# A change to a kernel

A Trainium2 kernel in raw Bass. Each change is traced through the code before it is run; then its result is given, and at the end why.

## The inputs

From the reference program:

~~~python
D_MODEL = 1024
BATCH = 1
SEQ = 512
DEPTH = 1
DEC_BATCH = 8
DEC_SEQ = 4
PAST_LEN = 2048
PAGE_SIZE = 128
D_MIX = D_MODEL
NSA_WIDTH = D_MIX // 2
GM_WIDTH = D_MIX - NSA_WIDTH
HEAD_DIM = 64
N_HEADS = NSA_WIDTH // HEAD_DIM
N_KV = 2
HPG = N_HEADS // N_KV
KV_WIDTH = N_KV * HEAD_DIM
L_BLK = 64
N_SEL = 16
WINDOW = 512
WIN_QBLK = 128
SEL_QBLK = 16
CMP_HIDDEN = 2 * HEAD_DIM
GM_DIM = 64
GM_GROUPS = GM_WIDTH // GM_DIM
CHUNK = 128
N_EGROUPS = 4
EXPERTS_PER_GROUP = 4
N_EXPERTS = N_EGROUPS * EXPERTS_PER_GROUP
TOP_K = 2
EXPERT_HIDDEN = 512
N_PROJ = NSA_WIDTH + 6 * KV_WIDTH + 3 * N_HEADS + 2 * GM_WIDTH
EPS = 1e-6
NEG_INF = -1e30
kernel_name = 'hymba_gmlp_nsa_hmoe_step'
~~~

The reference program's inputs, by name, type and shape:

~~~text
x_prompt: float32 [1, 512, 1024]
x_sample: float32 [8, 4, 1024]
cache_cmp_kv: float32 [1, 160, 128, 2, 2, 64]
cache_sel_kv: float32 [1, 160, 128, 2, 2, 64]
state_win_kv: float32 [1, 8, 512, 2, 2, 64]
page_table: int32 [8, 16]
norm1_g: float32 [1, 1024]
w_in: float32 [1, 1024, 2328]
pe_cmp: float32 [1, 2, 64, 64]
w_cmp1: float32 [1, 2, 4096, 128]
w_cmp2: float32 [1, 2, 128, 64]
gm_ln_g: float32 [1, 8, 64]
gm_ln_b: float32 [1, 8, 64]
w_spatial: float32 [1, 8, 128, 128]
b_spatial: float32 [1, 8, 128]
out_norm_g: float32 [1, 1024]
w_out: float32 [1, 1024, 1024]
norm2_g: float32 [1, 1024]
w_router_group: float32 [1, 1024, 4]
b_router_group: float32 [1, 4]
w_router_expert: float32 [1, 1024, 16]
b_router_expert: float32 [1, 16]
w_gate_e: float32 [1, 16, 1024, 512]
w_up_e: float32 [1, 16, 1024, 512]
w_down_e: float32 [1, 16, 512, 1024]
final_norm_g: float32 [1024]
~~~

## The kernel

This version passes the check below. Parts that the changes do not touch are left out, as marked.

~~~python
from contextlib import ExitStack
import numpy as np
import concourse.bass as bass
from concourse import mybir
F32 = mybir.dt.float32
I32 = mybir.dt.int32
U32 = mybir.dt.uint32
ALU = mybir.AluOpType
ACT = mybir.ActivationFunctionType
AX = mybir.AxisListType.X
P = 128
D = 1024
KD = D // P
SEQ = 512
NB, NT = 8, 4
NS = NB * NT
TOK = SEQ + NS
PT = SEQ // P
TILES = PT + 1
ROWS = [P] * PT + [NS]
# ... lines 21 to 28 left out
W = 512
# ... lines 30 to 39 left out
E, EH = 16, 512
FE = EH // P
CAP = 128
PASSES = -(-TOK // CAP)
# ... lines 44 to 47 left out
SLOT = 4096
# ... lines 49 to 119 left out
    earlier = (i[None, :] < i[:, None]).astype(np.float32).reshape(1, -1)
    return c, alibi, np.repeat(earlier, P, 0)
def hybrid_layer(nc, t, o):
    scratch_h2 = nc.dram_tensor("h2_rows", (TOK, D), F32, kind="Internal").ap()
    scratch_x3 = nc.dram_tensor("x3_rows", (TOK + CAP, D), F32, kind="Internal").ap()
    with ExitStack() as ctx:
# ... lines 126 to 128 left out
        def sem(name):
            if name not in sems:
                sems[name] = ctx.enter_context(nc.semaphore(name))
            return sems[name]
        ring = sb("ring", [P, 6, SLOT])
        xr = sb("xr", [P, 5120])
        qT = sb("qT", [P, HPG, TOK])
        ksT = sb("ksT", [P, TOK])
        kwT = sb("kwT", [P, TOK])
        kvn = sb("kvn", [P, TILES, W])
        ugr = sb("ugr", [P, TILES * W])
        vnr = sb("vnr", [P, TILES * W])
        tabs = sb("tabs", [P, 4096])
# ... lines 142 to 147 left out
        vcp = sb("vcp", [P, W])
# ... lines 149 to 152 left out
        pages = sb("pages", [1, P], I32)
        small = sb("small", [P, 160])
        osm = sb("osm", [P, 2, HD])
        rt = sb("rt", [P, 512])
        ints = sb("ints", [P, 96], I32)
        slots = qbd[:, :, :].rearrange("p b n -> p (b n)")
        slot_tokens = slots[:, 0:PASSES * E].bitcast(I32)
        slot_w = slots[:, PASSES * E:2 * PASSES * E]
        slot_row = kcs[:, 0:CAP]
        slot_row_i = kcs[:, P:P + CAP].bitcast(I32)
# ... lines 163 to 167 left out
        pb = [ctx.enter_context(nc.psum_tensor(f"pb{i}", [P, 512], F32)) for i in range(8)]
        ident = cst[:, C_ID:C_ID + P]
        ones = cst[:, C_ONE:C_ONE + P]
        xT = xr[:, 0:KD * TOK].rearrange("p (k n) -> p k n", k=KD)
        sq = [(ugr, vnr)[k // 4][:, (k % 4) * TOK:(k % 4 + 1) * TOK] for k in range(KD)]
# ... lines 173 to 178 left out
        w1 = ring[:, 0:2, :].rearrange("p s (l h) -> p s l h", h=P)
        hc = work[:, 0:1024].rearrange("p (c n) -> p c n", c=2)
        xp = ring[:, 4, 0:1024].rearrange("p (i c l n) -> p c i l n", i=PT, c=2, l=32)
# ... lines 182 to 185 left out
        lng = tabs[:, 0:512]
        lnb = tabs[:, 512:1024]
        wst = tabs[:, 1024:2048].rearrange("p (g n) -> p g n", g=GM)
        lsq = tabs[:, 2048:2560]
        wss = tabs[0:NS, 2560:2816].rearrange("p (g n) -> p g n", g=GM)
        bst = tabs[:, 2816:2824]
        bss = tabs[0:NS, 2824:2832]
        lst = tabs[:, 2832:2872]
# ... lines 194 to 201 left out
        prob = [tabs[:, 1024 * k:1024 * (k + 1)].rearrange("p (g n) -> p g n", g=G) for k in range(3)]
        pts = [xr[:, 3072 + 1024 * k:4096 + 1024 * k].rearrange("p (g n) -> p g n", g=G) for k in range(2)]
        xc = rt[:, 224:352]
        distance = tabs[:, 3072:3584]
        oT = tabs[:, 3584:4096]
        pcT = [rt[:, 0:128], oT[:, 0:128]]
        mixT = [work[:, 1024 * k:1024 * (k + 1)].rearrange("p (c n) -> p c n", c=KD) for k in range(2)]
        x2 = xr[:, :].rearrange("p (i n) -> p i n", i=TILES)
        g2 = tabs[:, 0:1024]
        h2 = [tabs[:, 1024 * (1 + k):1024 * (2 + k)] for k in range(2)]
        h2T = tabs[:, 3072:4096].rearrange("p (c n) -> p c n", c=KD)
        wr = work[:, 2048:2208].rearrange("p (c n) -> p c n", c=KD)
        br = work[:, 2208:2228]
        xe = [ugr[:, 1024 * k:1024 * (k + 1)] for k in range(2)]
        xeT = [vnr[:, 1024 * k:1024 * (k + 1)].rearrange("p (c n) -> p c n", c=KD) for k in range(2)]
        kvf = kvn[:, :, :].rearrange("p i n -> p (i n)")
        ye = [kvf[:, 1024 * k:1024 * (k + 1)] for k in range(2)]
        qf = qT[:, :, :].rearrange("p i n -> p (i n)")
# ... lines 220 to 226 stand in the diff
        def expert_units(b, first, eng, last, ahead=None):
            def unit(e, half, par):
                return e, b * E + e, par, b * (E // 2) + half
            def turn(*u):
                if ahead is not None:
                    ahead(*unit(*u))
            turn(0, 0, 0)
            first(*unit(0, 0, 0))
            turn(1, 0, 1)
            first(*unit(1, 0, 1))
            turn(2, 1, 0)
            last(*unit(0, 0, 0))
            first(*unit(2, 1, 0))
            turn(3, 1, 1)
            last(*unit(1, 0, 1))
            with eng.Fori(1, E // 2 - 1) as m:
                first(*unit(2 * m + 1, m, 1))
                turn(2 * m + 2, m + 1, 0)
                last(*unit(2 * m, m, 0))
# ... lines 246 to 253 stand in the diff
        def page_numbers(eng, first):
            return [eng.value_load(pages[0:1, first + j:first + j + 1], min_val=0, max_val=NPOOL - 1) for j in range(PAGES)]
        def load_pages(eng, numbers, table, dst, name, part=slice(0, 256)):
            for j, page in enumerate(numbers):
                eng.dma_start(dst[:, 256 * j + part.start:256 * j + part.stop],
# ... lines 259 to 279 left out
        def _(sp):
            def load(dst, src, name):
                sp.dma_start(dst, src).then_inc(sem(name), 16)
            def w_in(nb):
                a, b = CUT[nb]
                dst = ring[:, WIN_SLOT[nb], WIN_AT[nb]:WIN_AT[nb] + KD * (b - a)].rearrange("p (k n) -> p k n", k=KD)
                load(dst, t["w_in"][:, a:b].rearrange("(k p) n -> p k n", p=P), "ring_in%d" % WIN_SLOT[nb])
            cmp_dst = ring[:, 2:4, :].rearrange("p s n -> p (s n)")
            load(vec[:, 0:KD], t["g1"], "g1_in")
            a, b = CUT[BLK_Q]
            wv = ring[:, WIN_SLOT[BLK_Q], 0:KD * (b - a)].rearrange("p (k n) -> p k n", k=KD)
            for h in range(0, KD, KD // 2):
                load(xr[:, h * TOK:(h + KD // 2) * TOK], t["xT"][:, h * TOK:(h + KD // 2) * TOK], "x_in%d" % (h > 0))
# ... lines 293 to 298 left out
            load(ring[:, 0:2, :], t["w1"], "w1_in")
# ... lines 300 to 304 left out
            load(tabs[:, 1024:2048], t["ws_t"], "gm_in")
            load(tabs[0:NS, 2560:2816], t["ws_s"], "gm_in")
# ... lines 307 to 324 left out
            def state(hf):
                load(ring[:, STATE_SLOT[hf], :].rearrange("p (q n) -> p q n", q=HALF),
                     t["win"][hf * HALF:(hf + 1) * HALF].rearrange("q p n -> p q n"),
                     "ring_in%d" % STATE_SLOT[hf])
            def selected(hf, part=slice(0, 256), held=None):
                for q in range(0, HALF, 2):
                    load_pages(sp, held[q] if hf else page_numbers(sp, PAGES * q), t["sel_pages"], ring[:, SEL_SLOT[q], :],
                               "sel_in%d" % q, part)
            wo = ring[:, 4:6, :].rearrange("p s n -> p (s n)").rearrange("p (k n) -> p k n", k=KD)
# ... lines 334 to 337 left out
            def x_rows(i, name):
                load(x2[0:ROWS[i], i, :], t["x"][i * P:i * P + ROWS[i], :], name)
# ... lines 340 to 401 left out
            for i in range(TILES):
                sp.wait_ge(sem("out_ready"), i + 1)
                dst = o[0][i * P:(i + 1) * P, :] if i < PT else o[1]
                sp.dma_start(dst, x2[0:ROWS[i], i, :]).then_inc(sem("stored"), 16)
            sp.wait_ge(sem("stored"), 16 * TILES)
        @block.tensor
        def _(te):
            def mm(out, lhsT, rhs, start=True, stop=True):
                return nc.tensor.matmul(out, lhsT, rhs, start=start, stop=stop)
# ... lines 411 to 416 left out
            def compress(s):
                last = s == 3
# ... lines 419 to 449 left out
            def project(n):
# ... lines 451 to 456 left out
                bank = bank_of(n)
# ... lines 458 to 472 left out
            def turned(n):
# ... lines 474 to 479 left out
                bank = pb[4 + t % 2]
# ... lines 481 to 744 left out
            def out_product(i):
# ... lines 746 to 757 left out
                for n in range(2):
# ... lines 759 to 761 left out
                    for k in range(KD):
                        ins = mm(pb[4 + j % 3][0:ROWS[i], :], mixT[i % 2][:, k, 0:ROWS[i]],
                                 wo[:, k, W * n:W * n + W], k == 0, k == KD - 1)
                    ins.then_inc(sem("out_mm"), 1)
            def turn_normed(i):
                rows = ROWS[i]
# ... lines 768 to 774 left out
            def router(i):
                rows = ROWS[i]
# ... lines 777 to 780 left out
                for k in range(KD):
                    ins = mm(pb[7][0:rows, 0:20], h2T[:, k, 0:rows], wr[:, k, :], k == 0, k == KD - 1)
# ... lines 783 to 796 left out
            mm(pb[6][:, 0:TILES * E], cst[:, C_TRI:C_TRI + P], oh[:, :, :], True, False)
            for j in range(PT):
                ins = mm(pb[6][:, E * (j + 1):TILES * E], ones, oh[:, j:j + 1, :].to_broadcast([P, PT - j, E]),
                         False, j == PT - 1)
            ins.then_inc(sem("pos_mm"), 1)
            for j in range(PT):
                mm(pb[7][:, 0:E], ones, oh[:, j, :], j == 0, False)
            mm(pb[7][:, 0:E], ones[0:NS, :], oh[0:NS, PT, :], False, True).then_inc(sem("pos_mm"), 1)
            def slot_table(b):
                for i in range(TILES):
                    te.wait_ge(sem("in_slot"), TILES * b + i + 1)
                    for k in range(2):
                        ins = mm(pb[6][0:CAP, 128:128 + 2 * E], in_slot[0:ROWS[i], i, k, 0:CAP],
                                 slot_of[0:ROWS[i], k, i, :, :], i == 0 and k == 0, i == PT and k == 1)
                ins.then_inc(sem("slot_mm"), 1)
            slot_table(0)
            def rows_turned(e, n, par, turn):
                te.wait_ge(sem("xe_in%d" % par), 16 * (turn + 1))
                after(te, "xt_ready", 2 * n)
                for k in range(KD):
                    ins = nc.tensor.transpose(pb[k // 4][:, P * (k % 4):P * (k % 4) + CAP],
                                              xe[par][0:CAP, P * k:P * k + P], ident[0:CAP, 0:CAP])
                ins.then_inc(sem("xt_mm"), 1)
            def gate_up(e, n, par, turn):
                te.wait_ge(sem("xt_ready"), 2 * n + 2)
                after(te, "h_ready", n)
                for slots, bank, weights, done in ((WG, 2, "wg_in", "g_mm"), (WU, 3, "wu_in", "u_mm")):
                    te.wait_ge(sem(weights + "%d" % par), 16 * (turn + 1))
                    wv = ring[:, slots[par], :].rearrange("p (k f) -> p k f", k=KD)
                    for f in range(FE):
                        for k in range(KD):
                            ins = mm(pb[bank][:, CAP * f:CAP * f + CAP], wv[:, k, P * f:P * f + P],
                                     xeT[par][:, k, 0:CAP], k == 0, k == KD - 1)
                    ins.then_inc(sem(done), 1)
            def down(e, n, par, turn):
                te.wait_ge(sem("h_ready"), n + 1)
                te.wait_ge(sem("wd_in%d" % par), 16 * (turn + 1))
                after(te, "y_out0", n - 1)
                after(te, "y_out1", n - 1)
                wv = ring[:, WD[par], :].rearrange("p (f n) -> p f n", f=FE)
                for c in range(2):
                    for f in range(FE):
                        ins = mm(pb[4 + 2 * par + c][0:CAP, :], he[par][:, f, 0:CAP], wv[:, f, W * c:W * c + W], f == 0, f == FE - 1)
# ... lines 840 to 842 left out
            more = te.value_load(ints[0:1, 80:81], min_val=0, max_val=1)
            with te.If(more != 0):
                te.wait_ge(sem("y_out0"), E)
                te.wait_ge(sem("y_out1"), E)
                for b in range(1, PASSES):
                    slot_table(b)
# ... lines 849 to 854 stand in the diff
            for k in range(KD):
                if k % (KD // 2) == 0:
                    act.wait_ge(sem("x_in%d" % (k > 0)), 16)
                A(sq[k], xT[:, k, :], ACT.Square).then_inc(sem("sq_ready"), 1)
            act.wait_ge(sem("recip"), 1)
            A(rtok, rtok, ACT.Sqrt).then_inc(sem("rstd"), 1)
            def compress(s):
                for c in range(2):
                    act.wait_ge(sem("cmp_mm"), 2 * s + c + 1)
                    bank = pb[6 + c]
                    if c == 0:
                        A(hc[:, c, P * s:P * s + P], bank[:, 0:128], ACT.Gelu_apprx_tanh,
                          bias=peb[:, c:c + 1]).then_inc(sem("hc_ready"), 1)
                        continue
                    for b in range(2):
                        at = P * s + 64 * b
                        ins = A(hc[:, c, at:at + 64].rearrange("p (g j n) -> p j g n", g=G, n=2),
                                bank[:, 64 * b:64 * b + 64].rearrange("p (j g n) -> p j g n", g=G, n=2),
                                ACT.Gelu_apprx_tanh, bias=peb[:, c:c + 1])
                    ins.then_inc(sem("hc_ready"), 1)
            def samples_projected(nb, n, bank):
# ... lines 876 to 880 left out
                for j in range(4):
                    r = slice(NS * j, NS * j + NS)
                    if nb >= BLK_V:
                        ins = A((vn, ug)[nb - BLK_V][0:NS, PT, P * j:P * j + P], bank[r, 0:P], ACT.Gelu_apprx_tanh,
                                scale=rtok[r, PT:TILES])
                    elif nb == BLK_Q:
                        g, h = j // 2, 2 * (j % 2)
                        ins = A(stg[0:NS, n % 2, :].rearrange("p (h g d) -> p g h d", h=HPG, g=G)[:, g, h:h + 2],
                                bank[r, 0:P].rearrange("p (h d) -> p h d", h=2), ACT.Copy, scale=rsq[r, PT:TILES])
                    elif nb == BLK_KC:
                        dst = stk[0:NS, 0, P * j:P * j + P] if j < 2 else kvn[0:NS, PT, P * (j - 2):P * (j - 1)]
                        ins = A(dst, bank[r, 0:P], ACT.Copy, scale=rtok[r, PT:TILES])
                    else:
                        keys = min(70 * j + 70, 256) - 70 * j
                        ins = A(kvn[0:NS, PT, 256 + 70 * j:256 + 70 * j + keys], bank[r, 0:keys], ACT.Copy,
                                scale=rtok[r, PT:TILES])
                        if j == 3:
                            ins = A(gates[0:NS, PT, :], bank[r, keys:70], ACT.Copy, scale=rtok[r, PT:TILES])
                ins.then_inc(sem("proj_out"), 1)
            def projected(n):
                nb, i = divmod(n, TILES)
                rows = ROWS[i]
                act.wait_ge(sem("proj_done"), n + 1)
                bank = bank_of(n)
                if i == PT:
                    samples_projected(nb, n, bank)
                elif nb >= BLK_V:
                    A((vn, ug)[nb - BLK_V][0:rows, i, :], bank[0:rows, :], ACT.Gelu_apprx_tanh, scale=rtok[0:rows, i:i + 1]).then_inc(sem("proj_out"), 1)
                elif nb == BLK_Q:
                    if i >= 2:
                        act.wait_ge(sem("turned"), i - 1)
                    for g in range(G):
                        ins = A(stg[0:rows, n % 2, :].rearrange("p (h g d) -> p g h d", h=HPG, g=G)[:, g],
                                bank[0:rows, :].rearrange("p (g h d) -> p g h d", h=HPG, g=G)[:, g],
                                ACT.Copy, scale=rsq[0:rows, i:i + 1])
                    ins.then_inc(sem("proj_out"), 1)
                elif nb == BLK_KC:
                    if i == 0:
                        act.wait_ge(sem("turned"), TILES)
                    A(stk[0:rows, i % 4, :], bank[0:rows, 0:256], ACT.Copy, scale=rtok[0:rows, i:i + 1])
                    A(kvn[0:rows, i, 0:256], bank[0:rows, 256:512], ACT.Copy, scale=rtok[0:rows, i:i + 1]).then_inc(sem("proj_out"), 1)
                else:
                    A(kvn[0:rows, i, 256:512], bank[0:rows, 0:256], ACT.Copy, scale=rtok[0:rows, i:i + 1])
                    A(gates[0:rows, i, :], bank[0:rows, 256:280], ACT.Copy, scale=rtok[0:rows, i:i + 1]).then_inc(sem("proj_out"), 1)
# ... lines 925 to 927 left out
            def compressed_weights(hf):
                act.wait_ge(sem("cmp_biased"), hf + 1)
                A(small[:, 96:128], small[:, 96:128], ACT.Exp, scale=-1.0, bias=small[:, 128:129],
                  accum_out=small[:, 131:132]).then_inc(sem("pc_exp"), 1)
            def window_weights(hf):
                act.wait_ge(sem("win_biased"), hf + 1)
                A(pwin, pwin, ACT.Exp, scale=-1.0, bias=small[:, 130:131],
                  accum_out=small[:, 133:134]).then_inc(sem("pw_ready"), 1)
# ... lines 936 to 939 left out
            def selected_weights(hf):
                act.wait_ge(sem("sel_low"), hf + 1)
                A(psel, psel, ACT.Exp, scale=-1.0, bias=small[:, 129:130],
                  accum_out=small[:, 132:133]).then_inc(sem("ps_ready"), 1)
# ... lines 944 to 962 left out
            def compressed_exp(c):
                act.wait_ge(sem("pcx_ready"), c + 1)
                A(xc, xc, ACT.Exp, scale=-1.0).then_inc(sem("pce_ready"), 1)
# ... lines 966 to 969 left out
            def exponentials(s):
# ... lines 971 to 976 left out
                for h in hs:
                    for g in range(G):
# ... lines 979 to 981 left out
                        A(v, v, ACT.Exp, scale=-1.0, bias=rt[:, 160 + u % 32:161 + u % 32],
                          accum_out=rt[:, total:total + 1]).then_inc(sem("probs"), 1)
# ... lines 984 to 1009 left out
            A(gates[:, :, :], gates[:, :, :], ACT.Exp, scale=-1.0).then_inc(sem("gate_exp"), 1)
# ... lines 1011 to 1014 left out
            A(lst, lst, ACT.Sqrt).then_inc(sem("rstd"), 1)
# ... lines 1016 to 1035 left out
            for i in range(TILES):
                after(act, "mix_sq", i)
                A(ov[0:ROWS[i], i, :], ug[0:ROWS[i], i, :], ACT.Square,
                  accum_out=rt[0:ROWS[i], 362 + i:363 + i]).then_inc(sem("mix_sq"), 1)
# ... lines 1040 to 1056 left out
            for i in range(TILES):
                if i == PT:
                    act.wait_ge(sem("osamp_mm"), 1)
                    nc.scalar.copy(ov[0:NS, PT, :], pb[0][0:NS, :]).then_inc(sem("osamp_out"), 1)
                    act.wait_ge(sem("osamp_out"), 1)
                act.wait_ge(sem("mix_sq"), TILES + i)
                A(work[0:ROWS[i], 2560:3072], ov[0:ROWS[i], i, :], ACT.Square,
                  accum_out=rt[0:ROWS[i], 367 + i:368 + i]).then_inc(sem("mix_sq"), 1)
            act.wait_ge(sem("recip"), 3)
            A(rt[:, 362:372], rt[:, 362:372], ACT.Sqrt).then_inc(sem("rstd"), 1)
            def mixed(i):
# ... lines 1068 to 1070 left out
                for k in range(KD):
                    A(mixT[i % 2][:, k, 0:ROWS[i]], pb[k // 4][:, P * (k % 4):P * (k % 4) + ROWS[i]],
                      ACT.Copy, scale=vec[:, KD + k:KD + k + 1]).then_inc(sem("mixT_ready"), 1)
            def norm_of(i):
                for n in range(2):
                    act.wait_ge(sem("x2_ready"), 2 * i + n + 1)
                    after(act, "x2_sq", 2 * i + n)
                    A(work[0:ROWS[i], 2560:3072], x2[0:ROWS[i], i, W * n:W * n + W], ACT.Square,
                      accum_out=small[0:ROWS[i], 16 + 2 * i + n:17 + 2 * i + n]).then_inc(sem("x2_sq"), 1)
                act.wait_ge(sem("recip"), 4 + i)
                A(small[:, 48 + i:49 + i], small[:, 48 + i:49 + i], ACT.Sqrt).then_inc(sem("rstd"), 1)
            def rows_turned(i):
                act.wait_ge(sem("h2_turned"), i + 1)
                after(act, "logit_mm", i)
                nc.scalar.copy(h2T[:, 0:4, 0:ROWS[i]],
                               pb[2][:, :].rearrange("p (k n) -> p k n", k=4)[:, :, 0:ROWS[i]]).then_inc(sem("h2T_ready"), 1)
# ... lines 1087 to 1094 left out
            A(rt[:, 220:240], rt[:, 220:240], ACT.Exp).then_inc(sem("rt_exp"), 1)
            act.wait_ge(sem("rt_shifted"), 2)
            A(rt[:, 260:265], rt[:, 260:265], ACT.Exp).then_inc(sem("rt_exp"), 1)
            def rows_out(n):
                par = n % 2
                act.wait_ge(sem("xt_mm"), n + 1)
                after(act, "u_mm", n - 1)
                nc.scalar.copy(xeT[par][:, 0:4, 0:CAP], pb[0][:, :].rearrange("p (k n) -> p k n", k=4)[:, :, 0:CAP]
                               ).then_inc(sem("xt_ready"), 1)
            def silu(n):
                par = n % 2
                act.wait_ge(sem("g_mm"), n + 1)
                after(act, "h_ready", n - 1)
# ... lines 1108 to 1123 stand in the diff
            act.wait_ge(sem("flag_ready"), 1)
            more = act.value_load(ints[0:1, 80:81], min_val=0, max_val=1)
            with act.If(more != 0):
                act.wait_ge(sem("slots_ready"), 2 * PASSES)
                for b in range(1, PASSES):
# ... lines 1129 to 1137 stand in the diff
        @block.vector
        def _(dve):
            V = nc.vector
            chain = [0]
            def link(ins):
                chain[0] += 1
                ins.then_inc(sem("dve_step"), 1)
                dve.wait_ge(sem("dve_step"), chain[0])
# ... lines 1146 to 1153 left out
            for k in range(1, KD):
                link(V.tensor_tensor(sq[0], sq[0], sq[k], ALU.add))
            dve.sem_inc(sem("ss_ready"), 1)
            dve.wait_ge(sem("rs_mm"), 1)
            link(V.tensor_scalar(rtok, pb[6][:, 0:TILES], 1.0 / D, EPS, ALU.mult, ALU.add))
# ... lines 1159 to 1162 left out
            def position_bias():
                dve.wait_ge(sem("pe_in"), 48)
                dve.wait_ge(sem("w1_in"), 16)
                for l in range(32):
                    for c in range(2):
                        if l == 0:
                            ins = V.tensor_scalar(pacc[:, c, :], w1[:, c, l, :], pe[:, c, l:l + 1], None, ALU.mult)
                        else:
                            ins = V.scalar_tensor_tensor(out=pacc[:, c, :], in0=w1[:, c, l, :], scalar=pe[:, c, l:l + 1],
                                                         in1=pacc[:, c, :], op0=ALU.mult, op1=ALU.add)
                    link(ins)
                dve.sem_inc(sem("pacc_ready"), 1)
            def turned(t):
                nb, i = divmod(t + BLK_Q * TILES, TILES)
                rows = ROWS[i]
                dve.wait_ge(sem("turned"), t + 1)
                bank = pb[4 + t % 2]
                if nb == BLK_Q:
                    ins = V.tensor_tensor(qT[:, :, i * P:i * P + rows],
                                          bank[:, :].rearrange("p (h n) -> p h n", h=HPG)[:, :, 0:rows],
                                          cst[:, C_QF:C_QF + HPG][:, :, None].to_broadcast([P, HPG, rows]), ALU.mult)
                elif nb == BLK_KC:
                    if i < PT:
                        for c in range(2):
                            src = bank[:, 128 * c:128 * c + 128].rearrange("p (b l q) -> p q l b", b=2, q=2)
# ... lines 1188 to 1191 left out
                    ins = V.tensor_copy(ksT[:, i * P:i * P + rows], bank[:, 256:256 + rows])
                else:
                    ins = V.tensor_copy(kwT[:, i * P:i * P + rows], bank[:, 128 * 0:rows])
                ins.then_inc(sem("turn_out"), 1)
                if t == TILES - 1:
                    dve.wait_ge(sem("turn_out"), TILES)
                    for g in range(G):
                        ins = V.tensor_tensor(
                            qbd[64 * g:64 * g + 64, :, 16 * g:16 * g + 16].rearrange("p b (h n) -> p b h n", h=HPG),
                            qT[64 * g:64 * g + 64, :, SEQ:TOK].rearrange("p h (b n) -> p b h n", b=NB),
# ... lines 1202 to 1212 left out
            link(V.tensor_scalar(gall, gall, 1.0, None, ALU.add))
# ... lines 1214 to 1218 left out
            V.tensor_tensor(wss, wss, cst[0:NS, C_WS:C_WS + NS][:, None, :].to_broadcast([NS, GM, NS]), ALU.mult
# ... lines 1220 to 1307 left out
            def sampled_values(hf):
# ... lines 1309 to 1318 left out
                V.scalar_tensor_tensor(out=osm[:, hf, :], in0=sacc[:, 64:128], scalar=cst[:, C_GM + 1:C_GM + 2],
                                       in1=osm[:, hf, :], op0=ALU.mult, op1=ALU.add).then_inc(sem("samp_o"), 1)
# ... lines 1321 to 1377 left out
            def combine(pair):
# ... lines 1379 to 1392 left out
                V.tensor_tensor(ov[:, i, :], ov[:, i, :], scaled, ALU.add).then_inc(sem("combined"), 1)
# ... lines 1394 to 1433 left out
            rs = rt[:, 362:372]
            link(V.tensor_scalar(rs, rs, 1.0 / W, EPS, ALU.mult, ALU.add))
            V.reciprocal(rs, rs).then_inc(sem("recip"), 1)
# ... lines 1437 to 1449 left out
            dve.wait_ge(sem("iota"), 2)
# ... lines 1451 to 1455 left out
            def residual(i):
# ... lines 1457 to 1472 left out
                rs = small[:, 48 + i:49 + i]
                link(V.tensor_tensor(rs, small[:, 16 + 2 * i:17 + 2 * i], small[:, 17 + 2 * i:18 + 2 * i], ALU.add))
                link(V.tensor_scalar(rs, rs, 1.0 / D, EPS, ALU.mult, ALU.add))
                V.reciprocal(rs, rs).then_inc(sem("recip"), 1)
# ... lines 1477 to 1517 left out
            nowhere = work[0:CAP, 1920:1920 + E]
            def first_of(x, top, index, tmp, dst):
                n = tmp.shape[2]
                link(V.tensor_tensor(tmp, x, b3(top, n), ALU.not_equal))
                link(V.scalar_tensor_tensor(out=tmp, in0=tmp, scalar=64.0, in1=index, op0=ALU.mult, op1=ALU.add))
                link(V.tensor_reduce(first, tmp, AX, ALU.min))
                link(V.tensor_tensor(dst, tmp, b3(first, n), ALU.is_equal))
# ... lines 1525 to 1527 left out
            link(V.tensor_scalar(ohg, ohg, -1.0, BIG, ALU.add, ALU.mult))
            link(V.tensor_tensor(le.rearrange("p i (g e) -> p i g e", g=4), lg[:, :, 4:20].rearrange("p i (g e) -> p i g e", g=4),
                                 ohg[:, :, :, None].to_broadcast([P, TILES, 4, 4]), ALU.add))
            link(V.tensor_reduce(top1, le, AX, ALU.max))
            first_of(le, top1, i16, tmp16, both(ohs)[:, 0])
            link(V.scalar_tensor_tensor(out=le, in0=both(ohs)[:, 0], scalar=-2 * BIG, in1=le, op0=ALU.mult, op1=ALU.add))
            link(V.tensor_reduce(top2, le, AX, ALU.max))
            first_of(le, top2, i16, tmp16, both(ohs)[:, 1])
            V.tensor_tensor(oh, both(ohs)[:, 0], both(ohs)[:, 1], ALU.add).then_inc(sem("onehot_ready"), 1)
            V.tensor_tensor(ge, lgg, b3(gmax, 4), ALU.subtract).then_inc(sem("rt_shifted"), 1)
            V.tensor_tensor(ex2, top2, top1, ALU.subtract).then_inc(sem("rt_shifted"), 1)
            def slot_table(b):
                for i in range(TILES):
                    rows = ROWS[i]
                    V.tensor_tensor(in_slot[0:rows, i, :, 0:CAP], slot_row[0:rows, None, :].to_broadcast([rows, 2, CAP]),
                                    pos.rearrange("p (k i) -> p k i", k=2)[0:rows, :, i, None].to_broadcast([rows, 2, CAP]),
                                    ALU.is_equal).then_inc(sem("in_slot"), 1)
                dve.wait_ge(sem("slot_mm"), b + 1)
                found = pb[6][0:CAP, 128:128 + E]
                V.tensor_scalar(nowhere, found, 0.0, empty_row[0:CAP, :], ALU.is_equal, ALU.mult
                                ).then_inc(sem("nowhere"), 1)
                dve.wait_ge(sem("nowhere"), 2 * b + 1)
                V.scalar_tensor_tensor(out=slot_tokens[0:CAP, E * b:E * b + E], in0=nowhere, scalar=-1.0, in1=found,
                                       op0=ALU.add, op1=ALU.add).then_inc(sem("slots_ready"), 1)
                V.tensor_copy(slot_w[0:CAP, E * b:E * b + E], pb[6][0:CAP, 128 + E:128 + 2 * E]
# ... lines 1553 to 1556 left out
            link(V.tensor_reduce(gmax, ge, AX, ALU.add))
            link(V.reciprocal(gmax, gmax))
            link(V.tensor_scalar(w1c, ex2, 1.0, None, ALU.add))
# ... lines 1560 to 1569 left out
            link(V.tensor_reduce(pos, prod.rearrange("p (i e) -> p i e", e=E), AX, ALU.add))
# ... lines 1571 to 1574 left out
            link(V.tensor_scalar(top, top, CAP + 0.5, None, ALU.is_gt))
            V.tensor_copy(ints[:, 80:81], top).then_inc(sem("flag_ready"), 1)
            dve.wait_ge(sem("flag_ready"), 1)
            def rows_out(n):
                par = n % 2
                dve.wait_ge(sem("xt_mm"), n + 1)
                after(dve, "u_mm", n - 1)
                V.tensor_copy(xeT[par][:, 4:8, 0:CAP], pb[1][:, :].rearrange("p (k n) -> p k n", k=4)[:, :, 0:CAP]
                              ).then_inc(sem("xt_ready"), 1)
            def multiplied(n):
                par = n % 2
                dve.wait_ge(sem("u_mm"), n + 1)
                dve.wait_ge(sem("silu"), n + 1)
                after(dve, "y_mm", 2 * n - 2)
                V.tensor_tensor(he[par][:, :, 0:CAP], sg[par][:, :, 0:CAP], pb[3][:, 0:FE * CAP].rearrange("p (f n) -> p f n", f=FE), ALU.mult
# ... lines 1590 to 1606 stand in the diff
            more = dve.value_load(ints[0:1, 80:81], min_val=0, max_val=1)
            with dve.If(more != 0):
                for b in range(1, PASSES):
                    V.tensor_scalar(pos, pos, -float(CAP), None, ALU.add).then_inc(sem("nowhere"), 1)
                    dve.wait_ge(sem("nowhere"), 2 * b)
                    slot_table(b)
# ... lines 1613 to 1621 stand in the diff
                rows = ROWS[i]
                dve.wait_ge(sem("rstd"), 4 + TILES + i)
# ... lines 1624 to 1634 stand in the diff
                po.dma_start(dst, src).then_inc(sem(name), 16)
            nc.gpsimd.iota(ints[:, 20:25], pattern=[[P, TILES]], base=0, channel_multiplier=1).then_inc(sem("iota"), 1)
            cmp_dst = ring[:, 2:4, :].rearrange("p s n -> p (s n)")
            def half_pages(s):
                numbers = page_numbers(po, 32 * s + PAGES)
                after(po, "cmp_mm", 2 * s)
                load_pages(po, numbers, t["cmp_pages"], cmp_dst[:, PAGES * 256:], "cmp_in_po")
            def selected(hf, part=slice(0, 256), held=None):
                for q in (1, 3):
                    load_pages(po, held[q] if hf else page_numbers(po, PAGES * q), t["sel_pages"], ring[:, SEL_SLOT[q], :],
# ... lines 1645 to 1648 left out
            for i in range(TILES):
                po.wait_ge(sem("proj_out"), BLK_KC * TILES + i + 1)
                dst = o[2][i * P:i * P + P] if i < PT else o[3]
                po.dma_start(dst, stk[0:ROWS[i], i % 4, :]).then_inc(sem("kvc_first" if i == 0 else "kvc_out"), 16)
            half_pages(2)
            for i in range(TILES):
                rows = ROWS[i]
# ... lines 1656 to 1664 left out
            po.dma_start(o[8], vn[0:NS, PT, :]).then_inc(sem("gmv_out"), 16)
            held = {q: page_numbers(po, PAGES * (HALF + q)) for q in (1, 3)}
            po.wait_ge(sem("sel_mm"), 4)
            selected(1, KEYS, held)
            po.wait_ge(sem("samp_pv"), 1)
            for q in (1, 3):
                po.wait_ge(sem("sel_in%d" % q), 16 * 2 * PAGES)
# ... lines 1672 to 1677 stand in the diff
                po.dma_start(scratch_h2[i * P:i * P + rows, :], h2[i % 2][0:rows, :]
                             ).then_inc(sem("h2_out%d" % (i % 2)), 16)
                po.dma_start(scratch_x3[i * P:i * P + rows, :], x2[0:rows, i, :]).then_inc(sem("x2_out"), 16)
            po.wait_ge(sem("mix_used"), TILES)
            for k in range(2):
# ... lines 1683 to 1686 left out
            po.dma_start(scratch_x3[TOK:TOK + CAP, :], xe[0][0:CAP, :]).then_inc(sem("x2_out"), 16)
            po.wait_ge(sem("slots_ready"), 1)
            last_token = po.to_reg(TOK - 1)
            def gathered(n):
                after(po, "xt_mm", n - 1)
                po.indirect_dma_start(xe[n % 2][0:CAP, :], None, scratch_h2,
                                      bass.IndirectOffsetOnAxis(slot_tokens[0:CAP, n:n + 1].bitcast(U32), 0),
                                      bounds_check=last_token, oob_is_err=False).then_inc(sem("xe_in%d" % (n % 2)), 16)
# ... lines 1695 to 1701 stand in the diff
                gathered(E * b)
                gathered(E * b + 1)
                gathered(E * b + 2)
                for n in range(E * b + 3, E * b + E):
                    gathered(n)
# ... lines 1707 to 1723 stand in the diff
            po.wait_ge(sem("kv_out"), 32 * TILES)
            po.wait_ge(sem("gmv_out"), 16)
def _layouts(inp):
    def a(name):
        return np.asarray(inp[name])
    x = np.concatenate([a("x_prompt")[0], a("x_sample").reshape(NS, D)], 0)
    consts, alibi, earlier = constants()
# ... lines 1731 to 1735 left out
    return {
        "x": x,
        "xT": x.T.reshape(KD, P, TOK).transpose(1, 0, 2).reshape(P, KD * TOK),
# ... lines 1739 to 1749 left out
        "ws_s": np.tile(ws[:, :NT, :NT].transpose(2, 0, 1), (NB, 1, NB)).reshape(NS, GM * NS),
# ... lines 1751 to 1755 left out
        "g2": a("norm2_g")[0].reshape(1, D), "gf": a("final_norm_g").reshape(1, D),
        "w_gate": a("w_gate_e")[0].reshape(E, KD, P, EH).transpose(0, 2, 1, 3).reshape(E, P, SLOT),
        "w_up": a("w_up_e")[0].reshape(E, KD, P, EH).transpose(0, 2, 1, 3).reshape(E, P, SLOT),
        "w_down": a("w_down_e")[0].reshape(E, FE, P, D).transpose(0, 2, 1, 3).reshape(E, P, SLOT),
    }
_OUTS = [(SEQ, D), (NS, D)] + [(SEQ, 256), (NS, 256)] * 3 + [(NS, 512)]
_SHAPES = [(1, SEQ, D), (NB, NT, D)] + [(1, 1, SEQ, 2, G, HD), (1, NB, NT, 2, G, HD)] * 3 + [(1, NB, NT, GM, HD)]
# ... lines 1763 to 1777 left out
~~~

## The check

Each version is built for the chip and then run in the instruction-level simulator with its race detector on. The run must end, and the outputs must be finite and agree with the reference within bounds. A version can fail by a data race, a semaphore race, a deadlock, NaN or inf, wrong values, a read of memory that it has not written, or a refusal by the build. The simulator fills memory that was never written with NaN and refuses most reads of bytes that still belong to an earlier tile.

## Change 1, to the kernel above

~~~diff
--- before.py
+++ after.py
@@ -220,7 +220,16 @@
         he = [qf[:, 512 * k:512 * (k + 1)].rearrange("p (f n) -> p f n", f=FE) for k in range(2)]
         sg = [qf[:, 1024 + 512 * k:1024 + 512 * (k + 1)].rearrange("p (f n) -> p f n", f=FE) for k in range(2)]
         WG, WU, WD = (2, 4), (3, 5), (0, 1)
+        SPREAD = ((0, 0), (1, 0), (0, 1), (1, 1), (2, 0), (2, 1), (3, 0), (3, 1), (4, 0), (4, 1))
+        SUMMED = [[SPREAD.index((i, n)) + 1 for n in range(2)] for i in range(TILES)]
         gf = tabs[:, 0:1024]
+        y_last = tabs[:, 1024:2048]
+        token_row = tabs[:, 2048:2048 + TOK]
+        rows_of_last = tabs[:, 2592:2592 + TOK]
+        token_row_i = kwT[:, :].bitcast(I32)
+        last_slot = kwT[:, 0:1]
+        def adds_to(n):
+            return n if n < E else n - 1
         def after(eng, name, value):
             if not isinstance(value, int) or value > 0:
                 eng.wait_ge(sem(name), value)
@@ -246,8 +255,8 @@
                 first(*unit(2 * m + 2, m + 1, 0))
                 turn(2 * m + 3, m + 1, 1)
                 last(*unit(2 * m + 1, m, 1))
+            last(*unit(E - 2, E // 2 - 1, 0))
             first(*unit(E - 1, E // 2 - 1, 1))
-            last(*unit(E - 2, E // 2 - 1, 0))
             last(*unit(E - 1, E // 2 - 1, 1))
         def rows_of(g):
             return slice(64 * g, 64 * g + 64)
@@ -849,6 +858,20 @@
                 te.wait_ge(sem("slots_ready"), 2 * PASSES)
                 with te.Fori(1, PASSES) as b:
                     expert_units(b, gate_up, te, down, rows_turned)
+            def last_expert_spread(i, n):
+                j = SUMMED[i][n] - 1
+                te.wait_ge(sem("last_rows"), 2)
+                te.wait_ge(sem("y_out%d" % n), E)
+                after(te, "x3_summed", j - 5)
+                if i == PT:
+                    for q in (2 * n, 2 * n + 1):
+                        ins = mm(pb[j % 6][NS * (q % 2):NS * (q % 2) + NS, 0:256], rows_of_last[:, SEQ:TOK],
+                                 y_last[:, 256 * q:256 * q + 256])
+                else:
+                    ins = mm(pb[j % 6][:, :], rows_of_last[:, P * i:P * i + P], y_last[:, W * n:W * n + W])
+                ins.then_inc(sem("spread_mm"), 1)
+            for i, n in SPREAD:
+                last_expert_spread(i, n)
         @block.scalar
         def _(act):
             A = nc.scalar.activation
@@ -1108,16 +1131,17 @@
                 A(sg[par][:, :, 0:CAP], pb[2][:, 0:FE * CAP].rearrange("p (f n) -> p f n", f=FE), ACT.Silu).then_inc(sem("silu"), 1)
             def y_out(n):
                 act.wait_ge(sem("y_mm"), 2 * n + 1)
-                after(act, "y_added", 16 * (n - 1))
-                A(ye[n % 2][0:CAP, 0:512], pb[4 + 2 * (n % 2)][0:CAP, :], ACT.Copy, scale=slot_w[0:CAP, n:n + 1]).then_inc(sem("y_out0"), 1)
+                after(act, "y_added", 16 * adds_to(n - 1))
+                A((y_last if n == E - 1 else ye[n % 2])[0:CAP, 0:512], pb[4 + 2 * (n % 2)][0:CAP, :], ACT.Copy, scale=slot_w[0:CAP, n:n + 1]).then_inc(sem("y_out0"), 1)
             def experts(b):
                 rows_out(E * b)
-                for n in range(E * b, E * b + E):
+                for n in range(E * b, E * b + E - 1):
                     silu(n)
-                    if n + 1 < E * b + E:
-                        rows_out(n + 1)
+                    rows_out(n + 1)
                     if n > E * b:
                         y_out(n - 1)
+                y_out(E * b + E - 2)
+                silu(E * b + E - 1)
                 y_out(E * b + E - 1)
             act.wait_ge(sem("slots_ready"), 2)
             experts(0)
@@ -1129,9 +1153,11 @@
                     experts(b)
             for i in range(TILES + 1):
                 if i < TILES:
-                    act.wait_ge(sem("x3_in%d" % i), 16)
-                    A(ring[0:ROWS[i], 2 + i // 4, D * (i % 4):D * (i % 4) + D], x2[0:ROWS[i], i, :], ACT.Square,
-                      accum_out=small[0:ROWS[i], 32 + i:33 + i]).then_inc(sem("x3_sq"), 1)
+                    for n in range(2):
+                        act.wait_ge(sem("x3_summed"), SUMMED[i][n])
+                        A(ring[0:ROWS[i], 2 + i // 4, D * (i % 4) + W * n:D * (i % 4) + W * n + W],
+                          x2[0:ROWS[i], i, W * n:W * n + W], ACT.Square,
+                          accum_out=small[0:ROWS[i], 2 * i + n:2 * i + n + 1]).then_inc(sem("x3_sq"), 1)
                 if i >= 1:
                     act.wait_ge(sem("recip"), 3 + TILES + i)
                     A(small[:, 31 + i:32 + i], small[:, 31 + i:32 + i], ACT.Sqrt).then_inc(sem("rstd"), 1)
@@ -1590,17 +1616,27 @@
                                 ).then_inc(sem("h_ready"), 1)
             def y_out(n):
                 dve.wait_ge(sem("y_mm"), 2 * n + 2)
-                after(dve, "y_added", 16 * (n - 1))
-                V.tensor_scalar(ye[n % 2][0:CAP, 512:1024], pb[5 + 2 * (n % 2)][0:CAP, :], slot_w[0:CAP, n:n + 1], None, ALU.mult
+                after(dve, "y_added", 16 * adds_to(n - 1))
+                V.tensor_scalar((y_last if n == E - 1 else ye[n % 2])[0:CAP, 512:1024], pb[5 + 2 * (n % 2)][0:CAP, :], slot_w[0:CAP, n:n + 1], None, ALU.mult
                                 ).then_inc(sem("y_out1"), 1)
+            def last_expert_rows():
+                dve.wait_ge(sem("iota"), 3)
+                V.tensor_copy(token_row, token_row_i).then_inc(sem("last_rows"), 1)
+                dve.wait_ge(sem("last_rows"), 1)
+                link(V.tensor_copy(last_slot[0:CAP, :], slot_tokens[0:CAP, E - 1:E]))
+                V.tensor_scalar(rows_of_last[0:CAP, :], token_row[0:CAP, :], last_slot[0:CAP, :], None, ALU.is_equal
+                                ).then_inc(sem("last_rows"), 1)
             def experts(b):
                 rows_out(E * b)
-                for n in range(E * b, E * b + E):
-                    if n + 1 < E * b + E:
-                        rows_out(n + 1)
+                for n in range(E * b, E * b + E - 1):
+                    rows_out(n + 1)
                     multiplied(n)
                     if n > E * b:
                         y_out(n - 1)
+                    if n == 0:
+                        last_expert_rows()
+                y_out(E * b + E - 2)
+                multiplied(E * b + E - 1)
                 y_out(E * b + E - 1)
             dve.wait_ge(sem("slots_ready"), 2)
             experts(0)
@@ -1613,9 +1649,24 @@
                 dve.wait_ge(sem("slots_ready"), 2 * PASSES)
                 for b in range(1, PASSES):
                     experts(b)
+            def summed(i, n):
+                j = SUMMED[i][n]
+                if n == 0:
+                    dve.wait_ge(sem("x3_in%d" % i), 16)
+                dve.wait_ge(sem("spread_mm"), j)
+                bank = pb[(j - 1) % 6]
+                if i == PT:
+                    for q in (2 * n, 2 * n + 1):
+                        v = x2[0:NS, PT, 256 * q:256 * q + 256]
+                        ins = V.tensor_tensor(v, bank[NS * (q % 2):NS * (q % 2) + NS, 0:256], v, ALU.add)
+                else:
+                    v = x2[:, i, W * n:W * n + W]
+                    ins = V.tensor_tensor(v, bank[:, :], v, ALU.add)
+                ins.then_inc(sem("x3_summed"), 1)
             def mean_square(i):
-                dve.wait_ge(sem("x3_sq"), i + 1)
+                dve.wait_ge(sem("x3_sq"), 2 * i + 2)
                 rs = small[:, 32 + i:33 + i]
+                link(V.tensor_tensor(rs, small[:, 2 * i:2 * i + 1], small[:, 2 * i + 1:2 * i + 2], ALU.add))
                 link(V.tensor_scalar(rs, rs, 1.0 / D, EPS, ALU.mult, ALU.add))
                 V.reciprocal(rs, rs).then_inc(sem("recip"), 1)
             def last_norm(i):
@@ -1624,11 +1675,27 @@
                 V.scalar_tensor_tensor(out=x2[0:rows, i, :], in0=x2[0:rows, i, :], scalar=small[0:rows, 32 + i:33 + i],
                                        in1=gf[0:rows, :], op0=ALU.mult, op1=ALU.mult).then_inc(sem("out_ready"), 1)
             dve.wait_ge(sem("gf_in"), 16)
-            for i in range(TILES + 1):
-                if i < TILES:
-                    mean_square(i)
-                if i >= 1:
-                    last_norm(i - 1)
+            link(V.memset(small[:, 0:16], 1.0))
+            summed(0, 0)
+            summed(1, 0)
+            summed(0, 1)
+            summed(1, 1)
+            mean_square(0)
+            summed(2, 0)
+            last_norm(0)
+            mean_square(1)
+            summed(2, 1)
+            last_norm(1)
+            summed(3, 0)
+            mean_square(2)
+            summed(3, 1)
+            last_norm(2)
+            summed(4, 0)
+            mean_square(3)
+            summed(4, 1)
+            last_norm(3)
+            mean_square(4)
+            last_norm(4)
         @block.gpsimd
         def _(po):
             def store(dst, src, name, n=16):
@@ -1672,6 +1739,7 @@
             selected(1, VALUES, held)
             po.wait_ge(sem("attn_done"), 1)
             nc.gpsimd.iota(slot_row_i, pattern=[[1, CAP]], base=1, channel_multiplier=0).then_inc(sem("iota"), 1)
+            nc.gpsimd.iota(token_row_i, pattern=[[1, TOK]], base=0, channel_multiplier=0).then_inc(sem("iota"), 1)
             for i in range(TILES):
                 rows = ROWS[i]
                 po.wait_ge(sem("h2_ready"), i + 1)
@@ -1695,7 +1763,7 @@
             def added(n):
                 po.wait_ge(sem("y_out0"), n + 1)
                 po.wait_ge(sem("y_out1"), n + 1)
-                after(po, "y_added", 16 * n)
+                after(po, "y_added", 16 * adds_to(n))
                 po.indirect_dma_start(scratch_x3, bass.IndirectOffsetOnAxis(slot_tokens[0:CAP, n:n + 1].bitcast(U32), 0),
                                       ye[n % 2][0:CAP, :], None, compute_op=ALU.add).then_inc(sem("y_added"), 16)
             def experts(b):
@@ -1707,17 +1775,18 @@
                     added(n - 3)
                 added(E * b + E - 3)
                 added(E * b + E - 2)
-                added(E * b + E - 1)
+                if b:
+                    added(E * b + E - 1)
             po.wait_ge(sem("x2_out"), 16 * (TILES + 1))
             experts(0)
-            po.wait_ge(sem("y_added"), 16 * E)
+            po.wait_ge(sem("y_added"), 16 * (E - 1))
             po.wait_ge(sem("flag_ready"), 1)
             more = po.value_load(ints[0:1, 80:81], min_val=0, max_val=1)
             with po.If(more != 0):
                 po.wait_ge(sem("slots_ready"), 2 * PASSES)
                 for b in range(1, PASSES):
                     experts(b)
-                po.wait_ge(sem("y_added"), 16 * E * PASSES)
+                po.wait_ge(sem("y_added"), 16 * (E * PASSES - 1))
             po.sem_inc(sem("y_all"), 1)
             po.wait_ge(sem("kvc_first"), 16)
             po.wait_ge(sem("kvc_out"), 16 * (TILES - 1))
~~~

### Trace

1. The diff, in order.
   - Names: SPREAD, SUMMED; y_last = tabs 1024:2048, token_row = tabs 2048:2592, rows_of_last = tabs 2592:3136; kwT becomes token_row_i and last_slot; adds_to.
   - expert_units: last(14) moves before first(15).
   - Tensor: last_expert_spread, banks j % 6, spread_mm.
   - Scalar: y_out(15) goes to y_last, silu(15) follows y_out(14), squares are taken in halves into small 0:10.
   - Vector: last_expert_rows, the same reorder, summed, mean_square, memset, unrolled tail.
   - GpSimd: third iota, added(15) dropped in pass 0, y_added totals.

2. Unit order. On TE, m = 6 ends with last(13), then down(14), gate_up(15), down(15). Does down(14) hang? It needs h_ready 15 from multiplied(14). Vector runs rows_out(15), multiplied(14), y_out(13), y_out(14), multiplied(15), y_out(15). multiplied(14) needs u_mm 15, silu 15 and y_mm 26, all produced earlier. down(14) needs y_out0 and y_out1 at 13, given by y_out(12). gate_up(15) needs xt_ready 32 and h_ready 15. Scalar runs silu(14), rows_out(15), y_out(13), y_out(14), silu(15), where silu(15) needs g_mm 16. Every wait points backwards; no cycle.

3. Add counts. added(0)..added(14) give 15 DMAs, so 240 = 16 * (E - 1). added(16) waits 16 * adds_to(16) = 240; added(17) waits 256; added(31) waits 16 * 30, and the earlier adds are 15 + 15 = 30. The final value is 16 * 79. Is a ye buffer overwritten too soon? y_out(2) waits 16, so added(0) is done. y_out(16) waits 240, so added(14) left ye[0]. y_out(17) waits 240 and ye[1] was last read by added(13). y_out(18) waits 256, so added(16) is done. Counts agree.

4. kwT and the iota. `token_row_i` is written after `po.wait_ge(sem("attn_done"), 1)`, where the kcs iota already sits. Whether attn_done covers every kwT read, and whether a left-out alias uses kwT, is in omitted lines; the printed lines show no later use. The third iota is the third increment by one engine, so the Vector wait for 2 is met only after the slot_row iota, and last_expert_rows waits for 3.

5. last_expert_rows. last_slot is column 0 of the same kwT that holds the iota. Is the iota clobbered before it is read? `token_row` is copied with last_rows 1, waited, then last_slot is written and linked, then is_equal reads both. The Trainium skill says that the VectorE drain does not make a same-engine read-after-write safe; both reads here have a semaphore wait. slot_tokens column 15 is written before `slots_ready` 2. link is called only at n == 0, in pass 0, so the chain count is never advanced inside the If.

6. The tabs reuse. token_row falls in h2[1] (2048:3072), and rows_of_last reaches 3136, 64 columns into h2T. The write follows multiplied(0), hence u_mm 1, hence gathered(0), which reads scratch_h2 after its stores; the exact h2_out waits lie in left-out lines, but the gather needed them already. Router matmuls precede gate_up on TE. y_last (h2[0]) is written at y_out(15), later still. gf is 0:1024, disjoint.

7. Values. The product is sum over slots of (token == slot token) * y_last. found - 1 is the token for a full slot. An empty slot gets empty_row - 1, its definition being left out; gathered treats it as out of bounds above 543, so no column matches. y_last holds rows already scaled by slot_w, finite provided that xe was filled; `scratch_x3[TOK:...]` is stored from xe[0], and its fill is in left-out lines. K = 128, M = 128, N = 512 floats fills exactly one bank.

8. Banks on entry. j = 0..5 write pb0..pb5. pb0/pb1: gate_up(15) waited xt_ready 32. pb2/pb3: down(15) waited h_ready 16, which follows silu and the multiply. pb4: y_out(14) on Scalar precedes silu(15). pb5: y_out(14) on Vector precedes multiplied(15).
   In overflow passes, `y_out0 >= E` is already met, so does y_out(78) race pb4? It precedes silu(79) on strict-FIFO Scalar, and down(79) waits h_ready 80; Vector's y_out(78) likewise precedes multiplied(79). The moved lines close this. y_out(79) reads pb6/pb7, outside j % 6.

9. Bank reuse. j = 6 waits x3_summed 1 (pb0 read), j = 9 waits 4 (pb3 read). Vector's order (0,0),(1,0),(0,1),(1,1),(2,0),(2,1),(3,0),(3,1),(4,0),(4,1) equals SPREAD, so counts name the right halves.

10. Tile 4. q = 0 and 1 write partitions 0-31 and 32-63 of pb2, q = 2 and 3 the same of pb3, M = 32. Does the second start harm the first? The skill's PSUM page makes a zero region bank × quadrant, and these quadrants differ. Vector adds a PSUM input at partition 32 to an SBUF input at 0; there is only one SBUF input, so the different-quadrant hazard does not arise. The x2 slices are disjoint.

11. Tail waits. Scalar: squares need x3_summed 1, 3, then 2, 4, then recip 9. Vector: four sums, mean_square(0) at x3_sq 2, summed(2,0), last_norm(0) at rstd 9, available. Middle: last_norm(2) needs rstd 11; Scalar first squares tile 3 at x3_summed 7 and 8, both before last_norm(2). End: last_norm(3) follows sum 10, and mean_square(4) needs x3_sq 10. recip runs 9..13. No hang.

12. small 0:16. The memset is linked before x3_summed 1, so Scalar's accumulators land after it. For tile 4 partitions 32..127 keep 1.0, so the full-width add reads written bytes and the later Sqrt is finite. last_norm reads x2 after rstd, which follows the squares that waited for x3_summed; ordered. x2 is loaded before each summed(i, 0) by its own x3_in wait.

13. Weighing. No printed fault remains. The riskiest new access is the spread's write to pb4/pb5 while y_out may still read, closed by y_out preceding silu and multiplied of the last unit and by down's h_ready wait. Residual doubt rests on unseen kwT users and tabs aliases. The forecast is a pass.

Verdict before the run: it passes the check (chance of passing: 83 in 100).

### Result

The version passed the check. It also gave the right result on a Trainium2 chip.

## Why change 1 passed

A near version failed with a data race:

~~~text
PsumBankConflict: PSUM bank conflict (core 0): PE WRITE(pb1) and the earlier DVE READ(pb1) both use PSUM bank 1, partitions 0-31, and nothing orders them: the earlier instruction is DVE instruction #644 and engine PE is only synchronized with DVE instructions through #643.
Prior Instruction I-8758 : DVE TensorTensor wait:S[spread_mm]>=3 out=[dt.float32@xr_set+512:[[5120, 128], [1, 512]]] in=[dt.float32@pb1_set:[[512, 128], [1, 512]], dt.float32@xr_set+512:[[5120, 128], [1, 512]]] op=AluOpType.add  update:S[x3_summed]++1
[cut]
~~~

From that version to this one:

~~~diff
--- before.py
+++ after.py
@@ -860,5 +860,5 @@
                     expert_units(b, gate_up, te, down, rows_turned)
             def last_expert_spread(i, n):
-                j = 2 * i + n
+                j = SUMMED[i][n] - 1
                 te.wait_ge(sem("last_rows"), 2)
                 te.wait_ge(sem("y_out%d" % n), E)
@@ -871,11 +871,6 @@
                     ins = mm(pb[j % 6][:, :], rows_of_last[:, P * i:P * i + P], y_last[:, W * n:W * n + W])
                 ins.then_inc(sem("spread_mm"), 1)
-            last_expert_spread(0, 0)
-            last_expert_spread(1, 0)
-            last_expert_spread(0, 1)
-            last_expert_spread(1, 1)
-            for i in range(2, TILES):
-                for n in range(2):
-                    last_expert_spread(i, n)
+            for i, n in SPREAD:
+                last_expert_spread(i, n)
         @block.scalar
         def _(act):
@@ -1660,5 +1655,5 @@
                     dve.wait_ge(sem("x3_in%d" % i), 16)
                 dve.wait_ge(sem("spread_mm"), j)
-                bank = pb[(2 * i + n) % 6]
+                bank = pb[(j - 1) % 6]
                 if i == PT:
                     for q in (2 * n, 2 * n + 1):
~~~

The spread reuses six PSUM banks for ten matmul groups, and `after(te, "x3_summed", j - 5)` is only a count of Vector sums. It protects a bank only if the sum that empties it is number j - 5 or an earlier one. In this version `j = SUMMED[i][n] - 1` is the position in SPREAD. TE issues in SPREAD order, and Vector's ten `summed` calls follow the same order. So j = 7, tile (3, 1), waits for 2 sums, and bank 1 was emptied by the second, `summed(1, 0)`.

The near version used `j = 2 * i + n` while summing (0, 0), (1, 0), (0, 1). There bank 1 held (0, 1), whose sum is third, yet j = 7 still waited for 2. The message shows that sum: a TensorTensor waiting `spread_mm` >= 3, reading pb1, writing `xr_set+512`, which is `x2[:, 0, 512:1024]`. PE was synchronized only through #643, one short of #644. The PE write is likely the (3, 1) matmul; its line is cut.

The rule comes from the message and the PSUM page: two engines on one bank and quadrant must be ordered. The page gives a collision error on silicon; the near version on a chip is not run.

The trace in hindsight. Step 9 decided it: it compared Vector's order with SPREAD and tied j = 6 to sum 1 and j = 9 to sum 4. The write that broke nearby, j = 7 on pb1, is in this version tied to sum 2, which reads pb1, and fits the same count. Step 13 called the pb4/pb5 write riskiest; the near run points at the count in step 9, and step 8's closure also stands. Steps 4, 6 and 7 rested partly on left-out lines: other `kwT` users, the `h2_out` waits, `empty_row` and the fill of `xe`. The pass and the chip run settle these for the tested input. The overflow passes of steps 3 and 8 run only if `more` is nonzero, which nothing printed shows.

To carry over. When a change rotates PSUM banks under a counting semaphore, check for each reuse that the consumer's own n-th increment, in its issue order, is the read that empties that bank, especially where items are processed out of index order.
